# A change to a kernel

A Trainium2 kernel in Tile. Each change is traced through the code before it is run; then its result is given, and at the end why.

## The inputs

From the reference program:

~~~python
D_MODEL = 1024
BATCH = 1
SEQ = 512
DEPTH = 1
CHUNK = 64
CONV_CH = D_MODEL
CONV_WIDTH = 31
SG_WIDTH = D_MODEL
SG_HEADS = 8
SG_HEAD_DIM = SG_WIDTH // SG_HEADS
SG_BLOCK = 128
N_GROUPS = 4
EXPERTS_PER_GROUP = 8
N_EXPERTS = N_GROUPS * EXPERTS_PER_GROUP
TOP_K = 2
D_EXPERT = D_MODEL // 2
EXPERT_BLOCK = 256
IN_COLS = 2 * CONV_CH + 2 * SG_WIDTH + 2 * D_MODEL
EPS = 1e-6
DEPTH_2 = 2
N_META = 16
MIX_WIDTH = D_MODEL
ATTN_WIDTH = MIX_WIDTH // 2
CONV_WIDTH_2 = MIX_WIDTH - ATTN_WIDTH
HEAD_DIM = 64
N_Q_HEADS = ATTN_WIDTH // HEAD_DIM
N_KV_HEADS = 2
GROUP = N_Q_HEADS // N_KV_HEADS
KV_WIDTH = N_KV_HEADS * HEAD_DIM
CONV_GROUPS = 8
CONV_K = 3
WINDOW = 128
BLOCK = 128
LEAD_PAD = BLOCK - N_META
ROPE_THETA = 500000.0
ROT_DIM = HEAD_DIM // 4
D_FF = 4 * D_MODEL
IN_WIDTH = ATTN_WIDTH + 2 * KV_WIDTH + 3 * CONV_WIDTH_2
_drawn_inputs = setup_inputs
def setup_inputs(seed=0):
    out = dict(first_inputs(seed))
    for name, value in second_inputs(seed + 1).items():
        if name != "x":
            out[name + "_2"] = value
    return out
def setup_inputs(seed=0):
    import zlib
    import numpy as np
    out = dict(_drawn_inputs(seed))
    spreads = {}
    factors = {'sg_ln_g': 8.712,
     'b_sg': 18.482,
     'b_router_group': 50.854,
     'b_router_expert': 31.675,
     'sinks_2': 8.0,
     'conv_b': 3.312,
     'conv_ln_g': 5.864,
     'conv_ln_b': 6.898,
     'b_conv_out': 2.813,
     'sg_ln_b': 23.046,
     'b_sg_out': 3.339,
     'b_out': 3.79,
     'norm_ffn_g': 5.009}
    for name, (base, spread) in spreads.items():
        noise = np.random.default_rng([zlib.crc32(name.encode()), seed]).standard_normal(out[name].shape)
        drawn = base * np.exp(spread * noise) if base else spread * noise
        out[name] = __import__('jax').numpy.asarray(drawn.astype(out[name].dtype))
    for name, factor in factors.items():
        out[name] = (out[name] * factor).astype(out[name].dtype)
    return out
~~~

## The kernel

This version passes the check below. Parts that the changes do not touch are left out, as marked.

~~~python
from collections import deque
from contextlib import ExitStack
import numpy as np
import concourse.bacc as _bacc
import concourse.bass as bass
import concourse.tile as tile
from concourse import mybir
from concourse.bass import ds
from concourse.bass_utils import run_bass_kernel_spmd
F32 = mybir.dt.float32
F32R = mybir.dt.float32r
BF16 = mybir.dt.bfloat16
I32 = mybir.dt.int32
AF = mybir.ActivationFunctionType
ALU = mybir.AluOpType
AX = mybir.AxisListType
PSUM = bass.MemoryType.PSUM
D = 1024
KC = 8
T = 512
NT = 4
EPS = 1e-6
TAPS = 31
UNIT = 1024
NE = 32
NSTAT = 2
NHEAVY = 6
KEY = 1024
# ... lines 29 to 42 stand in the diff
CKS = 39
PARTS = 5
COMB = 18
CWAIT = 3
GWAIT = 2
FIRST = 4
NFIN = 2
SQL = 3
ORDER = ("MH",) * 6 + ("MM",)
TURNS = (
    {
        "conv": (4, 12, 15, 16, 24, 24, 2, 4, 8), "mlp": (6, 10, 12, 15, 14, 24, 1, 4, 6),
        "end": (4, 8, 10, 15, 18, 21, 1, 4, 5),
    },
    {
        "conv": (7, 14, 15, 15, 24, 24, 1, 4, 5), "mlp": (4, 8, 11, 11, 18, 20, 1, 4, 5),
        "end": (6, 11, 14, 20, 15, 12, 2, 8, 24),
    },
)
SLOTS = (
    {
        "norm": 40, "rows": 49, "rest": 50, "keys": 54, "q0": 59, "q1": 59, "vrows": 61, "q2": 65, "q3": 70,
        "vtok": 66, "s00": 71, "e00": 74, "s01": 72, "e01": 74, "share0": 76, "f00": 78, "f01": 82, "f02": 79,
        "f03": 87, "v0": 88, "s10": 77, "e10": 77, "s11": 80, "e11": 82, "share1": 88, "f10": 90, "f11": 91,
        "f12": 94, "f13": 93, "v1": 97, "s20": 86, "e20": 88, "s21": 88, "e21": 92, "share2": 94, "f20": 97,
        "f21": 98, "f22": 100, "f23": 102, "v2": 107, "s30": 92, "e30": 93, "s31": 97, "e31": 98, "share3": 102,
        "f30": 111, "f31": 108, "f32": 107, "f33": 111, "v3": 113, "sum0": 101, "stat0": 108, "sum1": 118,
        "spread0": 114, "outs0": 115, "sm0": 74, "em0": 74, "sm1": 76, "em1": 76, "sharem": 77, "fm0": 91, "fm1": 92,
        "vm": 92,
    },
    {
        "norm": 40, "rows": 50, "rest": 54, "keys": 52, "q0": 55, "q1": 62, "vrows": 58, "q2": 63, "q3": 68,
        "vtok": 69, "s00": 69, "e00": 73, "s01": 74, "e01": 74, "share0": 79, "f00": 81, "f01": 83, "f02": 85,
        "f03": 87, "v0": 88, "s10": 77, "e10": 77, "s11": 82, "e11": 84, "share1": 87, "f10": 88, "f11": 91,
        "f12": 93, "f13": 95, "v1": 96, "s20": 83, "e20": 85, "s21": 90, "e21": 90, "share2": 95, "f20": 97,
        "f21": 99, "f22": 101, "f23": 103, "v2": 104, "s30": 93, "e30": 93, "s31": 95, "e31": 98, "share3": 103,
        "f30": 105, "f31": 110, "f32": 107, "f33": 111, "v3": 112, "sum0": 100, "stat0": 106, "sum1": 114,
# ... lines 80 to 86 stand in the diff
    def __init__(self, spec):
        self.at, n = {}, 0
        for name, w in spec:
            self.at[name] = (n, w)
            n += w
        self.n = n
C1 = Cols([
    ("g_mix", 8), ("b_a1", 8), ("b_a2", 8), ("b_u", 8), ("b_ga", 8), ("b_gb", 8),
    ("conv_b", 8), ("cln_g", 8), ("cln_b", 8), ("b_co", 8), ("b_so", 8), ("b_out", 8),
    ("g_ffn", 8), ("g_fin", 8), ("g_sg", 8), ("conv_w", 8 * TAPS),
])
CS = Cols([
    ("ident", 128), ("tri", 128), ("ii", 64), ("eye32", 32), ("iota64", 64), ("iota128", 128), ("iota32", 32),
    ("g4", 4), ("e8", 8), ("sort", 32), ("cap", 32), ("off", 1), ("pid", 1), ("p64", 1), ("p3", 1),
])
C2 = Cols([("pre", 8), ("post", 8), ("mpre", 8), ("mpost", 8), ("ag", 4), ("cg", 4), ("cw", 12)])
class Stream:
    def __init__(self, nc, raw, parts, ahead):
        self.nc, self.raw, self.parts, self.ahead = nc, raw, parts, ahead
        self.todo, self.ready, self.split = deque(), deque(), 0
        self.late, self.loaded, self.lag = deque(), deque(), False
        self.n, self.spare = 0, {}
    def plan(self, *sources):
        self.todo.extend((s, True) for s in sources)
    def plan_raw(self, *sources):
        self.todo.extend((s, False) for s in sources)
    def _emit(self):
        nc = self.nc
        self.load(1)
        w, cut = self.loaded.popleft()
        if not cut:
            self.ready.append((w, None))
            return
        hi = self.parts.tile([128, UNIT], F32R, tag="whi", name="whi")
        lo = self.parts.tile([128, UNIT], F32R, tag="wlo", name="wlo")
        nc.scalar.activation(hi, w, AF.Copy)
        self.late.append((lo, w, hi))
        if not self.lag:
            self.lower()
        self.ready.append((hi, lo))
        self.split += 1
    def lower(self, n=99):
        for _ in range(min(n, len(self.late))):
            lo, w, hi = self.late.popleft()
            self.nc.vector.tensor_tensor(lo, w, hi.bitcast(F32), op=ALU.subtract)
    def begin(self, n, parts):
        src, m = [self.todo.popleft()[0] for _ in range(n)], UNIT // parts
        w = [self.raw.tile([128, UNIT], F32, tag="raw", name="raw") for _ in range(n)]
        for _ in range(n):
            self.ready.append((self.parts.tile([128, UNIT], F32R, tag="whi", name="whi"),
                               self.parts.tile([128, UNIT], F32R, tag="wlo", name="wlo")))
            self.split += 1
        pieces = [(i, slice(j * m, j * m + m)) for j in range(parts) for i in range(n)]
        self.cuts = deque((w[i], self.ready[i], s) for i, s in pieces)
        return [lambda i=i, s=s: self.nc.sync.dma_start(w[i][:, s], src[i][:, s]) for i, s in pieces]
    def cut(self, n):
        for _ in range(n):
            w, (hi, lo), s = self.cuts.popleft()
            self.nc.scalar.activation(hi[:, s], w[:, s], AF.Copy)
            self.nc.vector.tensor_tensor(lo[:, s], w[:, s], hi[:, s].bitcast(F32), op=ALU.subtract)
    def load(self, n):
        while self.todo and len(self.loaded) < n:
            src, cut = self.todo.popleft()
            new = self.spare.get(self.n)
            w = new() if new else self.raw.tile([128, UNIT], F32, tag="raw", name="raw")
            self.n += 1
            s = src() if callable(src) else src
            if isinstance(w, list):
                for i, t in enumerate(w):
                    self.nc.sync.dma_start(t, s[:, i * T:i * T + T])
            else:
                self.nc.sync.dma_start(w, s)
            self.loaded.append((w, cut))
    def take(self):
        if not self.ready:
            self._emit()
        w = self.ready.popleft()[0]
        return w if isinstance(w, list) else [w[:, :T], w[:, T:]]
    def get(self, ahead=None):
        self.prefetch(1 + (self.ahead if ahead is None else ahead))
# ... lines 167 to 170 left out
    def prefetch(self, n):
        while (self.todo or self.loaded) and (not self.ready or self.split < n and len(self.ready) - self.split < 6):
            self._emit()
class Kernel:
# ... lines 175 to 188 left out
    def dense(self, ps, x, w=None, ks=range(KC)):
# ... lines 190 to 220 left out
        self.nc.tensor.matmul(ps, self.ones, diag, start=True, stop=True)
# ... lines 222 to 249 left out
    def bank(self, name, shape=(128, T)):
        return self.ps.tile(list(shape), F32, tag="bank", bufs=8, name=name)
    def block1(self, x1):
        nc, tc, a, ws = self.nc, self.tc, self.a, self.ws
        chunk, bank, col = self.chunk, self.bank, self.col
# ... lines 255 to 279 left out
        held = []
# ... lines 281 to 290 left out
        def fetch(n):
            ws.lag = True
            ws.prefetch(n)
# ... lines 294 to 296 left out
        def products(ps, x, ahead=4):
# ... lines 298 to 304 left out
        with ExitStack() as es:
            rp = es.enter_context(tc.tile_pool(name="rp1", bufs=1, side="right", reuse_waits="tile"))
            def tmp(name, dt=F32):
                return rp.tile([128, T], dt, tag="tmp", bufs=5, name=name)
            def small(name):
                return rp.tile([128, NT], F32, tag="small", bufs=4, name=name)
            act(rp.tile([128, 1], F32, name="soon"), self.eps, AF.Sqrt)
# ... lines 312 to 314 left out
            loads = [lambda c=c: nc.sync.dma_start(x1[c], a["xT"][c]) for c in range(KC)]
            for load in w[:1] + loads[:1] + w[1:2] + loads[1:3] + w[2:3] + loads[3:4] + w[3:] + loads[4:]:
                load()
# ... lines 318 to 320 left out
            for c in range(KC):
# ... lines 322 to 324 left out
                act(hi, x1[c], AF.Copy, scale=col("g_mix", c))
# ... lines 326 to 328 left out
                act(sq[c], x1[c], AF.Square)
                stt(lo, x1[c], col("g_mix", c), hi.bitcast(F32), op0=ALU.mult, op1=ALU.subtract)
                xg.append((hi, lo))
                if c == KC - 1:
                    ws.prefetch(3)
# ... lines 334 to 343 left out
            def rms_rows(diag):
# ... lines 345 to 347 left out
                act(rp.tile([128, 1], F32, name="early"), self.eps, AF.Sigmoid)
                bg.extend((1.3, lambda c=c: normed(c)) for c in range(KC))
                bg.append(first.pop())
            def normed(c):
                n, hl = tmp("xn"), (chunk("xnh", F32R), chunk("xnl", F32R))
                stt(n, x1[c], col("g_mix", c), rsb, op0=ALU.mult, op1=ALU.mult)
# ... lines 354 to 358 left out
            wst = rp.tile([128, 8, 128], F32, name="wst")
            rows = {}
            ones_r = rp.tile([2, 128], F32R, name="ones_r")
            act(ones_r, self.ones[:2], AF.Copy)
            ypad = TAPS - 1
            A, y = [None] * KC, x1
            def padded(name):
                return rp.tile([128, T + ypad], F32, tag="A", bufs=KC, name=name)
# ... lines 367 to 487 left out
            st = rp.tile([128, NT, 2, 6], F32, name="st")
# ... lines 489 to 511 left out
            mv = rp.tile([128, NT, 2], F32, name="mv")
# ... lines 513 to 611 left out
    def mixed(self, x1, mix, rp, rt):
        nc = self.nc
        wr = rp.tile([128, KC, 4 + NE], F32, name="wr")
        nc.sync.dma_start(wr, self.a["wr"])
        self.br, br = rp.tile([128, 4 + NE], F32, name="br"), self.a["br"]
# ... lines 617 to 637 left out
        for c in range(KC):
# ... lines 639 to 643 left out
            nc.vector.scalar_tensor_tensor(x1[c], p, self.col("b_out", c), x[c], op0=ALU.add, op1=ALU.add)
            hg[c] = self.chunk("hg")
            nc.vector.tensor_scalar(hg[c], x1[c], self.col("g_ffn", c), None, op0=ALU.mult)
            if c == 0:
                nc.scalar.activation(acc, x1[c], AF.Square)
            else:
                sq = self.chunk("sq")
                nc.scalar.activation(sq, x1[c], AF.Square)
                nc.vector.tensor_tensor(acc, acc, sq, op=ALU.add)
                tokens(c - 1)
            if c == KC - 2:
                nc.scalar.activation(rp.tile([128, 1], F32, name="warm"), self.eps, AF.Sqrt)
        tokens(KC - 1)
        return acc, tok, pl
    def warm(self, n, bank=None):
# ... lines 659 to 662 left out
    def router(self, acc, tok, pl, rp):
        nc, a = self.nc, self.a
        V, tt = nc.vector, nc.vector.tensor_tensor
        def new(name, *shape, dt=F32, pool=None):
            return (pool or rp).tile([128] + list(shape), dt, name=name)
# ... lines 668 to 715 left out
        A = []
# ... lines 717 to 720 left out
        A = [t.rearrange("p t g e -> p t (g e)") for t in A]
# ... lines 722 to 852 left out
    def places():
# ... lines 854 to 858 left out
        groups = [[[(p, 64 * p, 64) for p in range(NSTAT)]]]
        for pair in ORDER:
            groups.append([left[x].pop(0) for x in pair])
        assert not any(left.values())
        return groups
    def pieces(self, g, b):
        ps = self.groups[g][b]
# ... lines 866 to 868 left out
    def steps(groups):
        out = [("gu", 0, 0, i) for i in range(8)] + [("down", 0, 0, k) for k in range(4)]
        due = []
        for g, blocks in enumerate(groups):
            for b in range(len(blocks) if g else 0):
                tail = g == len(groups) - 1 and b
# ... lines 875 to 881 left out
    def expert_units(self):
# ... lines 883 to 892 left out
        groups = self.groups = self.places()
        steps = [[src(p, j + 8 * (kind == "down")) for p, _, _ in groups[g][b]] for kind, g, b, j in self.steps(groups)]
# ... lines 895 to 910 left out
    def setup(self, g):
        blocks, table = self.groups[g], self.rwp if g else self.rw
# ... lines 913 to 930 left out
    def gather(self, g, *cs):
        blocks, P = self.groups[g], self.onehot[g]
# ... lines 933 to 949 left out
    def gathered(self, g, c):
        n = 128 * len(self.groups[g])
        k = T // n
        return self.xg[g][c // k][:, c % k * n:c % k * n + n]
    def experts(self, x1, rp, rest):
        nc, ws = self.nc, self.ws
        V, mm = nc.vector, nc.tensor.matmul
        groups, xg, onehot = self.groups, self.xg, self.onehot
        wsl, hs, onerow = {}, {}, {}
        first = self.a["w1"].shape[0] - 2 + 12 * NSTAT
        for i in range(EXTRA):
            ws.spare[first + i] = lambda: rp.tile([128, UNIT], F32, tag="y", bufs=6, name="spare")
        def first_weights():
            pw = self.bank("pw")
            for p, o, m in groups[0][0]:
                for t in range(NT):
                    mm(pw[o:o + m, 0:1], onehot[0][t][:, o:o + m].bitcast(F32), self.rw[:, t, NE + p:NE + p + 1],
                       start=t == 0, stop=t == NT - 1)
            wsl[0, 0] = rp.tile([128, 2], F32, tag="wsl", bufs=4, name="wsl")[:, 0:1]
            V.tensor_copy(wsl[0, 0], pw[:, 0:1])
        acc = {}
        def gu(g, b, j):
            if j == 0:
                acc["gu"] = self.bank("gate"), self.bank("up")
            ps = groups[g][b]
            w = [ws.take() if g else self.head.popleft() for _ in ps]
            po = acc["gu"][j % 2]
            for kk in range(2):
                c = 2 * (j // 2) + kk
                x = self.gathered(g, c)[:, b * 128:b * 128 + 128]
                for q, o, m in self.pieces(g, b):
                    mm(po[o:o + m], x[:, o:o + m], w[q][kk], start=c == 0, stop=c == KC - 1)
        def gu_end():
            gs, us = self.chunk("gs"), self.chunk("us")
            nc.scalar.activation(gs, acc["gu"][0], AF.Copy)
            V.tensor_copy(us, acc["gu"][1])
            return gs, us
        def hidden(g, b, gs, us):
            pt = [self.bank("gT"), self.bank("uT")]
            for src, dst in zip((gs, us), pt):
                for f in range(4):
                    s = slice(f * 128, f * 128 + 128)
                    nc.tensor.transpose(dst[:, s], src[:, s], self.ident)
            h = hs[g, b] = self.chunk("hs")
            nc.scalar.activation(h, pt[0], AF.Silu)
            V.tensor_tensor(h, h, pt[1], op=ALU.mult)
        def to_tokens(g, b, final):
            ps = groups[g][b]
            base = rp.tile([128, 1], F32, tag="base", bufs=2, name="base")
            V.tensor_scalar(base, self.cst({1: "pid", 2: "p64", 3: "p3"}[len(ps)]), float(ps[0][0] * KEY), None, op0=ALU.add)
            pt = ws.parts.tile([128, UNIT], F32R, tag="whi", name="PT")[:, :T] if final else self.chunk("PT", F32R)
            if g:
                wt = rp.tile([128, 2], F32, tag="wsl", bufs=4, name="wsl")
                junk = self.chunk("junk")
                for i in range(2):
                    V.scalar_tensor_tensor(junk, self.keyb[i], base, self.wb[i], op0=ALU.is_equal, op1=ALU.mult,
                                           accum_out=wt[:, i:i + 1])
                wsl[g, b] = wt[:, 0:1]
                V.tensor_tensor(wsl[g, b], wt[:, 0:1], wt[:, 1:2], op=ALU.add)
            V.tensor_scalar(pt, self.keyb[0], base, None, op0=ALU.is_equal)
            V.scalar_tensor_tensor(pt, self.keyb[1], base, pt.bitcast(F32), op0=ALU.is_equal, op1=ALU.add)
            return pt
        def down(g, b, k, final):
            ps = groups[g][b]
            if k == 0:
                acc["y"] = [self.bank("y0"), self.bank("y1")]
            py = acc["y"]
            w = [ws.take() if g else self.head.popleft() for _ in ps]
            if final and k == 0:
                ws.load(3 * len(ps) + LOAD)
            for h in range(2):
                for n, (q, o, m) in enumerate(self.pieces(g, b)):
                    i = (h + n) % 2
                    mm(py[i][o:o + m], hs[g, b][:, k * 128 + o:k * 128 + o + m], w[q][i], start=k == 0, stop=k == 3)
        def down_end(g, b, final):
            py = acc["y"]
            ys, wc = [], wsl[g, b]
            if final:
                both = [ws.parts.tile([128, UNIT], F32R, tag=n, name="y") for n in ("whi", "wlo")]
            else:
                both = [rp.tile([128, UNIT], F32R, tag="y", bufs=6, name="y") for _ in range(2)]
# ... lines 1031 to 1036 stand in the diff
        def combine(batch, c, bank=self.bank):
            pc = bank("pc")
            last = len(batch) - 1
            for n, (ys, pt) in enumerate(batch):
                yh, yl = ys[c // 4]
                s = slice((c % 4) * 128, (c % 4) * 128 + 128)
                mm(pc, yh[:, s], pt, start=n == 0, stop=False)
                mm(pc, yl[:, s], pt, start=False, stop=n == last)
            V.tensor_tensor(x1[c], x1[c], pc, op=ALU.add)
        class Spread:
            def __init__(self):
                self.pieces, self.left, self.credit = deque(), 1, 0.0
            def put(self, pieces, slots, wait):
                self.pieces.extend(pieces)
                self.left, self.credit, self.wait = slots, 0.0, wait
            def slot(self, n=1):
                if self.pieces:
                    self.left -= n
                    self.wait -= n
                    if self.wait < 0:
                        self.credit += n * len(self.pieces) / max(self.left + n, 1)
                        self.run(int(self.credit + 1e-6))
            def run(self, n):
                for _ in range(min(n, len(self.pieces))):
                    self.credit -= 1
                    self.pieces.popleft()()
        gathers, combines = Spread(), Spread()
        def slot(n=1):
            gathers.slot(n)
            combines.slot(n)
        def later(batch):
            if batch:
                combines.run(99)
                batch = [(ys, onerow.pop((g, b), None) or to_tokens(g, b, False)) for ys, g, b in batch]
                combines.put([lambda c=c: (combine(batch, c), combine(batch, c + 1)) for c in range(0, KC, 2)],
                             COMB, CWAIT)
        early, rest = rest
        early = dict(zip((0, 2, 3, 4), early))
        rest = deque(rest)
        batch, prev = [], None
        steps = self.steps(groups)
        for i, (kind, g, b, j) in enumerate(steps):
            if kind == "down":
                final = i >= len(steps) - 4
                if final and j == 0:
                    hidden(*prev)
                if not g and j == 0:
                    gathers.run(1)
                    hidden(*prev)
                    gathers.run(1)
                    prev = None
                if not g and j in (1, 3):
                    gathers.run(1)
                if not g and j == 2:
                    first_weights()
                if g and j == (1 if final else 0):
                    onerow[g, b] = to_tokens(g, b, final)
                down(g, b, j, final)
                if final:
                    combines.run(1 if j < 3 else 0)
                else:
                    slot()
# ... lines 1099 to 1106 stand in the diff
                        return [lambda bank, c=c: combine([(ys, onerow[g, b])], c, bank) for c in range(KC)]
                    batch.append((ys, g, b))
                    if len(batch) == 2:
                        later(batch)
                        batch = []
                continue
            if b == 0 and j == (0 if g else 5):
                gathers.run(99)
                if g + 1 < len(groups):
                    self.setup(g + 1)
                    ahead = steps.index(("gu", g + 1, 0, 0)) - i
                    gathers.put([lambda g=g, c=c: self.gather2(g + 1, c) for c in range(KC // 2)], ahead - 1,
                                GWAIT if g else 99)
            gu(g, b, j)
            if j == 1 and prev:
                hidden(*prev)
            if not g and j in early:
                early[j]()
            if g and rest and j > 1:
                rest.popleft()()
            if g == len(groups) - 1 and b and j > 5:
                combines.run(j - 6)
            else:
# ... lines 1130 to 1139 stand in the diff
        tt, ts, stt = V.tensor_tensor, V.tensor_scalar, V.scalar_tensor_tensor
        ctr = rp.tile([128, 1], F32, name="ctr")
        V.memset(ctr, 0.0)
        n = nc.values_load(self.ntot[0:1, 0:1], min_val=0, max_val=NE + 16)
        with tc.For_i(0, n, 1):
            def new(name, *shape, dt=F32):
                return rp.tile([128] + list(shape), dt, name=name)
            d, m, kk = new("od", NE), new("om", NE), new("ok", NE)
            ts(d, self.oov, ctr, -1.0, op0=ALU.subtract, op1=ALU.mult)
            tt(m, self.nov, d, op=ALU.is_gt)
            stt(m, d, 0.0, m, op0=ALU.is_ge, op1=ALU.mult)
            stt(kk, self.cst("iota32"), float(KEY), self.cst("cap"), op0=ALU.mult, op1=ALU.add)
            stt(kk, d, 128.0, kk, op0=ALU.mult, op1=ALU.add)
            key, ef, ei = new("okey", 1), new("oef", 1), new("oei", 1, dt=I32)
            stt(kk, kk, 1.0, m, op0=ALU.mult, op1=ALU.mult, accum_out=key)
            stt(m, m, 1.0, self.eo, op0=ALU.mult, op1=ALU.mult, accum_out=ef)
            V.tensor_copy(ei, ef)
            ts(ctr, ctr, 1.0, None, op0=ALU.add)
            e = nc.sync.value_load(ei[0:1, 0:1], min_val=0, max_val=NE - 1)
            buf = [self.chunk("o") for _ in range(6)]
            io = buf[0][:, :128]
            ts(io, self.cst("iota128"), key, None, op0=ALU.add)
            P, Pw, Pt = buf[1:4]
            for t in range(NT):
                s = slice(t * 128, t * 128 + 128)
                k0, k1 = (self.key[i][:, t:t + 1] for i in range(2))
                w0, w1 = (self.wts[i][:, t:t + 1] for i in range(2))
                ts(P[:, s], io, k0, None, op0=ALU.is_equal)
                stt(P[:, s], io, k1, P[:, s], op0=ALU.is_equal, op1=ALU.add)
                ts(Pw[:, s], io, k0, w0, op0=ALU.is_equal, op1=ALU.mult)
                ts(Pt[:, s], io, k1, w1, op0=ALU.is_equal, op1=ALU.mult)
            tt(Pw, Pw, Pt, op=ALU.add)
            pw = self.bank("pw")
            for t in range(NT):
                mm(pw[:, 0:1], Pw[:, t * 128:t * 128 + 128], self.ones[:, 0:1], start=t == 0, stop=t == NT - 1)
            wc = new("owc", 1)
            V.tensor_copy(wc, pw[:, 0:1])
            xs = []
            for q in range(2):
                p = self.bank("pg")
                for j in range(4):
                    o = p[:, j * 128:j * 128 + 128]
                    for t in range(NT):
                        for i, src in enumerate((self.hh, self.hl)):
                            mm(o, src[t][q][:, j * 128:j * 128 + 128].bitcast(F32), P[:, t * 128:t * 128 + 128],
                               start=t + i == 0, stop=t + i == NT)
                xs.append(buf[4 + q])
                V.tensor_copy(xs[q], p)
            pgu = [self.bank("gate"), self.bank("up")]
            def weights(j, h):
                w = buf[(0, 2, 3)[(2 * j + h) % 3]]
                nc.sync.dma_start(w, self.a["we"][ds(e, 1), j].rearrange("o p n -> (o p) n")[:, h * 512:h * 512 + 512])
                return w
            for j in range(8):
                for h in range(2):
                    c = 2 * (j // 2) + h
                    mm(pgu[j % 2], xs[c // 4][:, (c % 4) * 128:(c % 4) * 128 + 128], weights(j, h),
                       start=c == 0, stop=c == KC - 1)
            gus, pT = [], []
            for i in range(2):
                gus.append(buf[(1, 4)[i]])
                V.tensor_copy(gus[i], pgu[i])
                pT.append(self.bank("oT"))
                for f in range(4):
                    mm(pT[i][:, f * 128:f * 128 + 128], gus[i][:, f * 128:f * 128 + 128], self.ident, start=True, stop=True)
            hid = buf[5]
            nc.scalar.activation(hid, pT[0], AF.Silu)
            tt(hid, hid, pT[1], op=ALU.mult)
            py = [self.bank("y0"), self.bank("y1")]
            for k in range(4):
                for h in range(2):
                    mm(py[h], hid[:, k * 128:k * 128 + 128], weights(8 + k, h), start=k == 0, stop=k == 3)
            base = new("obase", 1)
            ts(base, self.cst("pid"), key, None, op0=ALU.add)
            PT = buf[1]
            ts(PT, self.keyb[0], base, None, op0=ALU.is_equal)
            stt(PT, self.keyb[1], base, PT, op0=ALU.is_equal, op1=ALU.add)
            ys = [buf[4], buf[0]]
            for h in range(2):
                ts(ys[h], py[h], wc, None, op0=ALU.mult)
            for c in range(KC):
                pc = self.bank("pc")
                mm(pc, ys[c // 4][:, (c % 4) * 128:(c % 4) * 128 + 128], PT, start=True, stop=True)
                tt(x1[c], x1[c], pc, op=ALU.add)
# ... lines 1224 to 1260 left out
        u, ps = self.ws.get(), self.pair("p")
# ... lines 1262 to 1275 left out
    def leave(self, x, meta, evac, chain, make, at):
        us, ps = [self.ws.get(2) for _ in range(3)], [self.pair("p") for _ in range(3)]
        makers = [self.Maker(*make(hf)) for hf in range(2)]
        for hf in range(2):
            cols = self.half(meta, hf)
            w = cols.stop - cols.start
            for i in range(3):
# ... lines 1283 to 1293 left out
                if hf and i == 0:
                    self.ws.prefetch(3)
        return makers
    def enter(self, x, meta, chain, makers, evac, at, order=range(KC)):
        us, ps = [self.ws.get(2 - i) for i in range(3)], [self.pair("p") for _ in range(3)]
        for hf in range(2):
            cols = self.half(meta, hf)
            w = cols.stop - cols.start
            def hook(n):
# ... lines 1303 to 1308 left out
                else:
                    makers[1].step()
                    if n == 7:
                        self.ws.prefetch(1)
# ... lines 1313 to 1316 left out
        self.ws.prefetch(2)
# ... lines 1318 to 1408 left out
    def block2(self, h, left, out):
# ... lines 1410 to 1430 left out
        of, op = C1.at["g_fin"][0], C2.at["pre"][0]
# ... lines 1432 to 1451 left out
        def first(c):
# ... lines 1453 to 1469 left out
            if c == KC - 1:
                self.ws.prefetch(2)
        us, ps = [self.ws.get(1 - i) for i in range(2)], [self.pair("p") for _ in range(3)]
# ... lines 1473 to 1480 left out
        self.ws.prefetch(3)
# ... lines 1482 to 1854 left out
    on = (d < 16)[:, None]
# ... lines 1856 to 1939 left out
def body(tc, a):
    nc = tc.nc
    with ExitStack() as es:
# ... lines 1943 to 1948 left out
        k.ws = Stream(nc, raw, parts, 3)
# ... lines 1950 to 1957 left out
        with ExitStack() as e1:
            k.ck = e1.enter_context(tc.tile_pool(name="ck", bufs=1))
            k.ps = e1.enter_context(tc.tile_pool(name="ps", bufs=1, space=PSUM))
            mix = k.block1(x2)
            with tc.tile_pool(name="rs", bufs=1, side="right", reuse_waits="tile") as rs:
                with tc.tile_pool(name="rt", bufs=1, side="right", reuse_waits="tile") as rt:
# ... lines 1964 to 1967 left out
                with tc.tile_pool(name="rp", bufs=1, side="right", reuse_waits="tile") as rp:
                    left = k.experts(x2, rp, rest)
# ... lines 1970 to 1981 left out
~~~

## The check

Each version is built for the chip and then run in the instruction-level simulator with its race detector on. The run must end, and the outputs must be finite and agree with the reference within bounds. A version can fail by a data race, a semaphore race, a deadlock, NaN or inf, wrong values, a read of memory that it has not written, or a refusal by the build. The simulator fills memory that was never written with NaN and refuses most reads of bytes that still belong to an earlier tile. Tile gives a tile its slot at its first write; tiles of one tag take their slots in the order in which the code first writes them, while other ready work may be reordered; a deadlock over slots is found when the kernel is built.

## Change 1, to the kernel above

~~~diff
--- before.py
+++ after.py
@@ -29,14 +29,12 @@
 NLIGHT = 8
 EARLY = 3
 STEP = 0.66
-LOAD = 6
+LOAD = 3
 NCH = 6
 EXTRA = 4
 CX = 3
 RING = 18
 TAIL = 8
-AHEAD = 17
-OVER = 3
 RST = 10
 POS = (1, 3, 4)
 RAW = 8
@@ -80,7 +78,7 @@
         "spread0": 112, "outs0": 113,
     },
 )
-WARM1 = 6
+WARM1 = 4
 WARM2 = 6
 LOWER = 3
 class Cols:
@@ -1031,6 +1029,8 @@
             for h in range(2):
                 yh, yl = (t[:, h * T:h * T + T] for t in both)
                 nc.scalar.activation(yh, py[h], AF.Copy, scale=wc)
+                if final and not h:
+                    ws.prefetch(1)
                 V.scalar_tensor_tensor(yl, py[h], wc, yh.bitcast(F32), op0=ALU.mult, op1=ALU.subtract)
                 ys.append((yh, yl))
             return ys
@@ -1099,8 +1099,8 @@
                 if j == 3:
                     if final:
                         combines.run(99)
+                        self.overflow(x1, rp)
                         ws.lag = True
-                        ws.prefetch(1)
                     ys = down_end(g, b, final)
                     if final:
                         self.warm(WARM1)
@@ -1130,10 +1130,6 @@
                 slot()
             if j == 7:
                 prev = (g, b) + gu_end()
-                if (g, b) == (OVER, len(groups[g]) - 1):
-                    gathers.run(99)
-                    ws.load(AHEAD)
-                    self.overflow(x1, rp)
     def overflow(self, x1, rp):
         nc, tc = self.nc, self.tc
         V, mm = nc.vector, nc.tensor.matmul
~~~

### Trace

1. The diff, in order.
 - `LOAD` 6 -> 3: how many units `ws.load(3 * len(ps) + LOAD)` queues past the last block.
 - `AHEAD`, `OVER` removed: their printed uses are in the last hunk.
 - `WARM1` 6 -> 4: argument of `self.warm`.
 - `down_end`: `ws.prefetch(1)` between the h=0 activation and its subtraction, final block only (tags `whi`, `wlo`).
 - Final `down`, j == 3: `self.overflow(x1, rp)` added after `combines.run(99)`; the old `ws.prefetch(1)` removed.
 - `gu` j == 7: the `gathers.run(99)`, `ws.load(AHEAD)` and `self.overflow` block removed.

2. Removed names. The printed readers of `OVER` and `AHEAD` are exactly the deleted lines. Lines 895-910 and other omitted ranges cannot be read here.

3. Removed `gathers.run(99)`. Could a gather be lost? At `b == 0 and j == 0` of every g > 0 the code itself runs `gathers.run(99)` before `self.setup(g + 1)` and `gu`. For g=3 the group-4 gathers therefore finish at the latest by the first `gu` of group 4. Nothing depended on the removed flush for completeness.

4. Does the overflow still find its inputs? It reads `self.ntot`, `oov`, `nov`, `eo`, `key`, `wts`, `keyb`, `hh`, `hl`, all produced before the call. Tile releases a tile after all its accessors, so a later reader lengthens its life. The final `to_tokens` at j=1 still reads `keyb`, so that one hardly changes. `hh` and `hl` now live past the last gather: t runs over 4 and q over 2 for each, so 8 + 8 = 16 tiles stay held until the loop.

5. PSUM at the new call. At final j=3, `down` has written `y0` and `y1` with `stop=k == 3`; `down_end` reads them only after the loop. Is there a bank deadlock? The tag has 8 slots; two are held, leaving 6. One trip creates `pw`, `pg`, `pg`, `gate`, `up`, `oT`, `oT`, `y0`, `y1` and 8 `pc`: 17 tiles.
 - First part: `pw` ends at the copy to `wc`, each `pg` at `V.tensor_copy(xs[q], p)`.
 - Middle: of `gate`, `up` and the two `oT` at most two are live together; then `y0`, `y1` are two, released after the scaling.
 - Last: each `pc` ends at its add into `x1[c]`.
 Slots come from a free pool, not from a fixed position 8 tiles back, so at most four simultaneously necessary tiles fit in six. The held pair is not reallocated because its reads in `down_end` are still outstanding. A second trip repeats the same allocation behind the back-edge barrier, and a zero-trip loop leaves the pair untouched.

6. Accumulation bits. Does the loop disturb the held sums? Both held groups are complete, and the Trainium skill's PSUM page states that `first_mm` clears written bits in the bank it targets, not data. The loop's matmuls use other banks, since live tiles do not share a bank. The sums survive, closing the question on both counts.

7. Values in `x1`. The loop adds each overflow product with `tt(x1[c], x1[c], pc, op=ALU.add)`. Previously queued combines are flushed first; the final block's combine is returned as lambdas and runs later. Each contribution still enters once; only the fp32 addition order moves. `ctr` is cleared once before the loop and the call occurs once, since `final and j == 3` is the last step.

8. Local aliases inside the loop. `buf[5]` holds `xs[1]` until `gu` ends, then `hid`; `buf[4]` goes from `xs[0]` to `gus[1]` to `ys[0]`; `buf[0]`, `buf[2]` and `buf[3]` carry weights and then `buf[0]` becomes `ys[1]`. These same-tile reuses are dependencies that Tile tracks, and the call's position changes none of them.

9. Weight loads before the loop. Could a DMA need a slot that only a post-loop instruction frees? `NE - NSTAT - NHEAVY` = 24 experts and `ORDER` contains 6 + 2 = 8 M blocks, consistent with three experts per M block. At final k=0, after three `take`s, `ws.load(9 + 3)` asks for 12 loaded units. Nine are consumed by k=1..3, before the overflow; only three sit loaded across it. The passing version asked for 15 there and for 17 ahead of its own loop. The new peak is smaller, and slots needed by later DMAs among the 12 are released by pre-loop matmuls.

10. Chunk pressure. The loop wants six `chunk("o")` tiles out of `CKS` = 39. At this place no gathered group is being prepared and `combines.run(99)` has released the PT chunks of the previous batch; the last `PT` is in `whi`, and y tiles lie elsewhere. At the old place `hh`/`hl` were live as well, with a freshly gathered group 4. The concern is whether spare units (the `isinstance(w, list)` case, perhaps sized by `TAIL`) count on the 16 chunks that now remain held. Those allocations are omitted, so the printed lines establish no overflow.

11. The moved `prefetch(1)`. `whi` has `PARTS` = 5 slots: `PT`, `y` and the prefetched `hi` are three. The `whi` write order is PT, `yh` for h=0, then the prefetched `hi`. `ws.lag = True` was set before `down_end`, so `_emit` only queues `lo` in `late`; its first write comes in `lower`, after `yl` first writes the `wlo` y tile. Hence `yl` does not wait on the new `lo`. If loaded units exist, `load(1)` starts no extra DMA: three are present. The inserted ACT copy reads raw data already loaded and is independent of `py`; h=1's activation then follows on the same engine and reads `py[1]`, unaffected.

12. Engines around the loop. The loop DMAs start on `nc.sync` after the earlier loads; `weights` writes `buf` tiles distinct from the held raw tiles. `value_load` of `ei` follows its tracked `tensor_copy`. Semaphores come from Tile, and the loop's back edge has a full barrier; by step 9 the pending pre-loop DMAs have no post-loop dependency to form a cycle.

13. Weighing: the riskiest new access is the post-loop read of `py`, closed by its live-tile ownership while six banks serve the loop. Lifetime extension of `hh`/`hl` is the residual deadlock risk through unseen spare allocation; the shown load counts fall rather than rise. `WARM1` merely reduces the warm argument. The forecast is a pass, with deadlock as the main alternative.

Verdict before the run: it passes the check (chance of passing: 70 in 100).

### Result

The version deadlocked.

~~~text
DeadlockException: Deadlock detected!
Tile pw_7301 (needed by I-7241, BassTileLoopBlock from kernel.py::1140) is waiting for a slot of tag 'bank' of pool 'ps' (bufs=8); only 2 of that tag's slots are held (by y0_7099, y1_7100), but this control-flow block can't start until as many are free as its body uses.
If the tiles on a line above must be live at the same time, raise bufs= for their tag or give some of them another tag.
  line 1974, in kernel: with tile.TileContext(nc) as tc:
~~~

## Trying a fix

The message says that `pw`, the loop block's first bank tile, waits although only two of the eight slots of `bank` are held, by `y0` and `y1`. The block needs its banks free before it starts, and six are too few. The body makes 17 bank tiles, so it likely uses all eight slots; step 5 counted only what must be live together. `down` writes `y0` and `y1`; their last readers stand in `down_end`. The added `self.overflow(x1, rp)` precedes that call, so the block waits for slots whose readers come after it. A repair must put both reads ahead of the block. Calling it after `down_end` does so and keeps the late overflow, its flushed combines, the moved prefetch and `WARM1`; a call before the final `down` would bring it forward again.

~~~diff
--- before.py
+++ after.py
@@ -1100,8 +1100,8 @@
                     if final:
                         combines.run(99)
-                        self.overflow(x1, rp)
                         ws.lag = True
                     ys = down_end(g, b, final)
                     if final:
+                        self.overflow(x1, rp)
                         self.warm(WARM1)
                         return [lambda bank, c=c: combine([(ys, onerow[g, b])], c, bank) for c in range(KC)]
~~~

With `down_end` ahead of the loop, `y0` and `y1` are released by instructions that do not wait for it, so all eight banks can come free. The final y halves stay in `whi` and `wlo`, which the body does not use, and the deferred `lo` still follows `yl`. The remaining risk is the six `chunk("o")` tiles: their block reservation may meet held `hh`, `hl` or left-out chunks. The message names only `bank`, which makes that second fault less likely. Chance of passing: 83 in 100.

The patched version passed the check.

The run confirms that the loop block and its six chunks get their slots with `down_end` first; it does not show how many banks the block reserves, so "likely uses all eight slots" stays an inference. The patched version was not run on a chip. The patch cures the fault and adds no barrier. It gives up only the call's place ahead of `down_end`: the overflow now follows the final evacuation. The sentence "A repair must put both reads ahead of the block" was too strict: a call before the first writes of `y0` and `y1` would also keep that pair from holding slots, at the price of an earlier overflow.

## Why change 1 failed

Step 5's free-pool argument leaves out that condition for the start of the block.

Before the change, the call followed `gu_end()`, which had already traced the reads of `gate` and `up`, and `gathers.run(99)`. That block's own `y0` and `y1` were not yet written. Whether another block's `down` was under way there depends on lines of `steps` that are left out; that version was built, so the loop could get its slots.

On a chip. The build stops while the instructions are being ordered, so no program exists and nothing reaches a chip.

The trace in hindsight. Step 5 reached the right place and had the slots, the holders and the tiles per trip. It then closed with "at most four simultaneously necessary tiles fit in six", as if the block could start with fewer slots free than its body uses.

In this kernel, with the calls in the order `down`, `overflow`, `down_end`, two slots could return only after the loop. Set against a body that makes more bank tiles than the tag has slots, that order was the warning.

Step 12's "no post-loop dependency to form a cycle" speaks only of the pending DMAs; the slots of `y0` and `y1` did depend on `down_end` after the loop. Step 13 repeats the error in "while six banks serve the loop". The ownership of `py` that it names does protect the data, but it also holds the two slots. Its residual deadlock risk named `hh` and `hl`, a different resource from the one reported; the patched version still holds the chunk demand across the same loop and passed.

To carry over. When a control-flow block such as a `tc.For_i` is moved, list the tiles of each tag its body uses that are first written before it and still have a use after it. Where that use stays behind the block, the slots of those that the body does not itself use must be subtracted before asking whether the whole block can start, not whether the body's momentary peak fits.
